# A change to a kernel

A Trainium2 kernel in Tile for eight cores. Each change is traced through the code before it is run; then its result is given, and at the end why.

## The inputs

From the reference program:

~~~python
D_MODEL = 1024
BATCH = 1
SEQ = 256
DEPTH = 2
GRID_W = 64
NA_HEADS = 8
NA_HEAD_DIM = 64
NA_WIDTH = NA_HEADS * NA_HEAD_DIM
NA_KH_MAX = 8
NA_KW = 16
FN_GROUPS = 8
FN_GROUP_DIM = 64
FN_WIDTH = FN_GROUPS * FN_GROUP_DIM
LRU_BLOCKS = 8
LRU_BLOCK_DIM = 64
LRU_WIDTH = LRU_BLOCKS * LRU_BLOCK_DIM
LRU_C = 8.0
CONV_W = 4
CONV_PAD_LEFT = 2
N_BRANCH = 3
BRANCH_WIDTH = 512
SPLITS = [NA_WIDTH, 2 * NA_WIDTH, 3 * NA_WIDTH, 3 * NA_WIDTH + FN_WIDTH,
          3 * NA_WIDTH + FN_WIDTH + LRU_WIDTH, 3 * NA_WIDTH + FN_WIDTH + 2 * LRU_WIDTH]
IN_COLS = 3 * NA_WIDTH + FN_WIDTH + 2 * LRU_WIDTH + N_BRANCH * D_MODEL
D_FF = 3 * D_MODEL
N_EXPERTS = 8
TOP_K = 2
D_FF_EXPERT = D_FF // TOP_K
N_DENSE = (DEPTH + 1) // 2
N_MOE = DEPTH // 2
RMS_EPS = 1e-6
kernel_name = 'hybrid_na_fnet_rglru_moe_encoder'
_drawn_inputs = setup_float32
def setup_float32(seed: int = 0) -> dict:
    key = jax.random.key(0)
    ks = jax.random.split(key, 24)
    f32 = jnp.float32
    def nrm(kk, shape, scale):
        return jax.random.normal(kk, shape, f32) * scale
    a_c = jax.random.uniform(ks[11], (DEPTH, 2, LRU_WIDTH), f32, 0.9, 0.999)
    a_base = a_c ** (1.0 / LRU_C)
    lru_lambda = jnp.log(a_base) - jnp.log1p(-a_base)
    return {
        'x': nrm(ks[0], (BATCH, SEQ, D_MODEL), 1.0),
        'norm_mix_g': 1.0 + nrm(ks[1], (DEPTH, D_MODEL), 0.02),
        'w_in': nrm(ks[2], (DEPTH, D_MODEL, IN_COLS), D_MODEL ** -0.5),
        'b_in': nrm(ks[3], (DEPTH, IN_COLS), 0.02),
        'na_rpb': nrm(ks[4], (DEPTH, NA_HEADS, 2 * NA_KH_MAX - 1, 2 * NA_KW - 1), 0.02),
        'conv_w': nrm(ks[5], (DEPTH, CONV_W, LRU_WIDTH), CONV_W ** -0.5),
        'conv_b': nrm(ks[6], (DEPTH, LRU_WIDTH), 0.02),
        'lru_wa': nrm(ks[7], (DEPTH, 2, LRU_BLOCKS, LRU_BLOCK_DIM, LRU_BLOCK_DIM), LRU_BLOCK_DIM ** -0.5),
        'lru_ba': nrm(ks[8], (DEPTH, 2, LRU_WIDTH), 0.02),
        'lru_wx': nrm(ks[9], (DEPTH, 2, LRU_BLOCKS, LRU_BLOCK_DIM, LRU_BLOCK_DIM), LRU_BLOCK_DIM ** -0.5),
        'lru_bx': nrm(ks[10], (DEPTH, 2, LRU_WIDTH), 0.02),
        'lru_lambda': lru_lambda,
        'w_branch': nrm(ks[12], (DEPTH, N_BRANCH, BRANCH_WIDTH, D_MODEL), BRANCH_WIDTH ** -0.5),
        'w_out': nrm(ks[13], (DEPTH, D_MODEL, D_MODEL), D_MODEL ** -0.5),
        'norm_ffn_g': 1.0 + nrm(ks[14], (DEPTH, D_MODEL), 0.02),
        'ffn_w_gu': nrm(ks[15], (N_DENSE, D_MODEL, 2 * D_FF), D_MODEL ** -0.5),
        'ffn_w_down': nrm(ks[16], (N_DENSE, D_FF, D_MODEL), D_FF ** -0.5),
        'router_w': nrm(ks[17], (N_MOE, D_MODEL, N_EXPERTS), D_MODEL ** -0.5),
        'moe_w_gu': nrm(ks[18], (N_MOE, N_EXPERTS, D_MODEL, 2 * D_FF_EXPERT), D_MODEL ** -0.5),
        'moe_w_down': nrm(ks[19], (N_MOE, N_EXPERTS, D_FF_EXPERT, D_MODEL), D_FF_EXPERT ** -0.5),
        'final_g': 1.0 + nrm(ks[20], (D_MODEL,), 0.02),
    }
def setup_float32(seed=0):
    import zlib
    import numpy as np
    out = dict(_drawn_inputs(seed))
    spreads = {}
    factors = {'na_rpb': 14.599, 'lru_ba': 26.001, 'lru_bx': 7.631, 'final_g': 8.692}
    for name, (base, spread) in spreads.items():
        noise = np.random.default_rng([zlib.crc32(name.encode()), seed]).standard_normal(out[name].shape)
        drawn = base * np.exp(spread * noise) if base else spread * noise
        out[name] = __import__('jax').numpy.asarray(drawn.astype(out[name].dtype))
    for name, factor in factors.items():
        out[name] = (out[name] * factor).astype(out[name].dtype)
    return out
def setup_inputs():
    return {k: jnp.asarray(v).astype(jnp.bfloat16) for k, v in setup_float32(0).items()}
~~~

## The kernel

This version passes the check below. Parts that the changes do not touch are left out, as marked.

~~~python
import contextlib
import numpy as np
import concourse.bass as bass
from concourse import mybir
BF = mybir.dt.bfloat16
F16 = mybir.dt.float16
F32 = mybir.dt.float32
ALU = mybir.AluOpType
AF = mybir.ActivationFunctionType
RG = [list(range(8))]
ALL = ("core_a", "core_b", "hbm")
CAP = 96
def input_shard_spec():
    return {
        "na_rpb": (None, ALL, None, None),
        "conv_w": (None, None, ALL),
        "conv_b": (None, ALL),
        "lru_wa": (None, None, ALL, None, None),
        "lru_wx": (None, None, ALL, None, None),
        "lru_ba": (None, None, ALL),
        "lru_bx": (None, None, ALL),
        "lru_lambda": (None, None, ALL),
# ... lines 23 to 39 left out
    oh = np.zeros((8, 128, 16), np.float32)
# ... lines 41 to 45 left out
def kernel(tc, ins, outs):
    nc = tc.nc
    out = outs[0]
    T = _tables()
    dr = {k: nc.inline_tensor(v, name="tbl_" + k) for k, v in T.items()}
    pid = nc.partition_id()
    with contextlib.ExitStack() as es:
# ... lines 53 to 57 left out
        def W(shape, dt, name, tag=None):
            return wp.tile(shape, dt, name=name, tag=tag or name)
        def S(shape, dt, name, bufs=1, tag=None):
            return ap.tile(shape, dt, name=name, tag=tag or name, bufs=bufs)
        def PS(shape=(128, 512), dt=F32):
            return pp.tile(list(shape), dt, name="bank", tag="bank")
        es.enter_context(tc.manual_schedule(engines={mybir.EngineType.PE, mybir.EngineType.Pool}))
        sy, sc, ve, po, pe = nc.sync, nc.scalar, nc.vector, nc.gpsimd, nc.tensor
        def after(dma, inst):
            tc.add_manual_dep(dma.ins, inst.ins.name,
                              mybir.DependencyInfo(mybir.DependencyClass.Sync, mybir.DependencyReason.DATA))
# ... lines 69 to 71 left out
        ident = W([128, 128], F16, "ident")
        def where(out_, in_, pattern, base, mult, op, fill=0.0):
            po.affine_select(out=out_, in_=in_, pattern=pattern, compare_op=op, fill=fill, base=base, channel_multiplier=mult)
        where(identb[:], one16[:], [[-1, 128]], 0, 1, ALU.is_equal)
# ... lines 76 to 80 left out
        sc.dma_start(out=gn[:], in_=ins["norm_mix_g"].rearrange("l (p s) -> p l s", s=8))
# ... lines 82 to 87 left out
        SEG = {"q": 0, "k": 1, "v": 2, "uf": 3, "ux": 4, "ug": 5}
        PLACE = [("ux", 0), ("q", 2), ("uf", 3), ("k", 4), ("ug", 5), ("v", 6)]
        win = [ins["w_in"][l].rearrange("(p s) c -> p s c", s=8) for l in range(2)]
        def load_wa(l, nm):
            pl = dict(PLACE)[nm]
            return sy.dma_start(out=wa[l][:, :, pl, :], in_=win[l][:, :, bass.ds(pid * 64 + SEG[nm] * 512, 64)])
        def load_wg(l, k):
            return sy.dma_start(out=wg[l][:, :, k, :], in_=win[l][:, :, bass.ds(pid * 128 + 3072 + k * 1024, 128)])
        def load_wb(l):
            wb[l] = W([128, 3, 4, 128], BF, f"wb{l}", tag="wb")
            return sy.dma_start(out=wb[l][:], in_=ins["w_branch"][l].rearrange("k (p s) c -> p k s c", s=4))
        def load_wo(l):
            wo[l] = W([128, 8, 128], BF, f"wo{l}", tag="wo")
            return sy.dma_start(out=wo[l][:], in_=ins["w_out"][l].rearrange("(p s) c -> p s c", s=8))
        cw = W([128, 2, 4], BF, "cw")
        lrp = W([128, 3, 2], BF, "lrp")
        def load_lrp(j, nm):
            po.dma_start(out=lrp[:, j, :], in_=ins[nm].rearrange("l a d -> (a d) l"))
# ... lines 106 to 120 left out
        def load_rb(l):
            return sy.dma_start(out=rb[:, l], in_=bass.AP(rpt, l * 465 + 4 * 31 - 48, [[1, 64], [31, 7], [1, 64]]))
# ... lines 123 to 142 left out
        late = [lambda hf=hf, j=j: sy.dma_start(out=fgu[:, 4 * hf:4 * hf + 4, j, :], in_=v[:, 4 * hf:4 * hf + 4, bass.ds(pid * 384 + j * 3072, 384)])
                for hf in range(2) for j in range(2)]
        lfd = [lambda q=q: sy.dma_start(out=fdn[:, 2 * q:2 * q + 2], in_=fdv[:, 2 * q:2 * q + 2]) for q in range(4)]
        late = [late[0], lfd[0]] + late[1:]
        mgu = W([128, 8, 3072], BF, "mgu")
        mgv = ins["moe_w_gu"][0, 0].rearrange("(p s) c -> p s c", s=8)
        mdv = ins["moe_w_down"][0, 0].rearrange("(i p) c -> p i c", p=128)
# ... lines 150 to 154 left out
        ncds = W([128, 128], F16, "ncds")
        oh = W([128, 2, 8], F32, "oh")
        rw = W([128, 8, 8], BF, "rw")
        fg = W([128, 128], BF, "fg")
        def mgu_load(m, q, b):
            o = b * 1536 + m * 256
            return lambda: sy.dma_start(out=mgu[:, q * 4:q * 4 + 4, o:o + 256], in_=mgv[:, q * 4:q * 4 + 4, o:o + 256])
        late += [lambda: load_rb(1)]
        late += [lambda: sy.dma_start(out=brow[:, 1], in_=ins["b_in"][1:2, 0:3072].rearrange("o (g r) -> o g r", g=6)[:, :, bass.ds(pid * 64, 64)])]
        late += lfd[1:]
        late += [lambda nm=nm: load_wa(1, nm) for nm in ("ux", "q", "uf", "k", "ug", "v")]
        late += [mgu_load(0, 0, 0)]
        late += [lambda k=k: load_wg(1, k) for k in range(3)]
        late += [lambda: load_wb(1), lambda: load_wo(1)]
        late += [lambda: sy.dma_start(out=oh[:].rearrange("p a b -> p (a b)"), in_=dr["oh"][bass.ds(pid, 1)].rearrange("o p e -> (o p) e")),
                 lambda: sy.dma_start(out=rw[:], in_=ins["router_w"][0].rearrange("(p s) e -> p s e", s=8))]
        late += [mgu_load(m, q, b) for m in range(6) for q in range(2) for b in range(2) if m + q + b]
        mdn = []
        def mdn_load(e, i, n):
            def go():
                if e + i == 0:
                    t = [W([128, 6, 1024], BF, "mdna", tag="fgu"), W([128, 3, 1024], BF, "mdnb", tag="fdn"), W([128, 3, 1024], BF, "mdnc", tag="wg0")]
                    mdn.extend([(t[0], i) for i in range(6)] + [(t[1], i) for i in range(3)] + [(t[2], i) for i in range(3)])
                t, j = mdn[i]
                return sy.dma_start(out=t[:, j:j + n, e * 512:e * 512 + 512], in_=mdv[:, i:i + n, e * 512:e * 512 + 512])
            return go
        late += [mdn_load(e, i, n) for e in range(2) for i, n in ((0, 3), (3, 3), (6, 3), (9, 2), (11, 1))]
        late += [lambda: sy.dma_start(out=fg[:], in_=ins["final_g"][bass.ds(pid * 128, 128)].rearrange("(o c) -> o c", o=1).to_broadcast([128, 128]))]
        def release(n, inst):
            for _ in range(n):
                if late:
                    after(late.pop(0)(), inst)
# ... lines 187 to 198 left out
        def behind(second, first):
            tc.add_manual_dep(second.ins, first.ins.name,
                              mybir.DependencyInfo(mybir.DependencyClass.NoSync, mybir.DependencyReason.DATA))
        turn = [0]
        st = {}
        def entry(*dsts):
            turn[0] += 1
            cm = tc.collective(replica_groups=RG, shared_outs=list(dsts), sems=len(dsts), stream=("even", "odd")[turn[0] % 2])
            return cm, cm.__enter__()
        def bcast(*jobs, entered=None):
            cm, cc = entered or entry(*[j[0] for j in jobs])
            incs = []
            for i, (dst, src, pattern, sizes, form) in enumerate(jobs):
                incs.append(cc.remote_dma_broadcast_einops(dst, src, remote_sem=cc.sems[i], sizes=sizes, **{form: pattern}))
            for i, j in enumerate(jobs):
                cc.wait_inc(cc.sems[i], incs[i], acquire=[j[0]])
            cm.__exit__(None, None, None)
        def r_pow(ms, ims):
            rc = S([128, 2], F32, "rc")
            po.tensor_tensor(rc[:], ms[:], half[:], ALU.pow)
            return ms, rc, ims
        def r_diag(ms, rc, want_rms):
            dr_ = S([128, 2, 128], F16, "dr")
            for h in range(2):
                st["dr"] = ve.tensor_scalar(dr_[:, h, :], ident[:], rc[:, h:h + 1], None, ALU.mult)
            if not want_rms:
                return dr_, None
            rm_ = S([128, 2], F32, "rmsc")
            ve.tensor_tensor(rm_[:], ms[:], rc[:], ALU.mult)
            dm = S([128, 2, 128], F16, "dm")
            for h in range(2):
                st["dm"] = ve.tensor_scalar(dm[:, h, :], ident[:], rm_[:, h:h + 1], None, ALU.mult)
            return dr_, dm
        def r_spread(dr_):
            pr = PS()
            pe.matmul(pr[:, 0:256], one16[:], dr_[:].rearrange("p a b -> p (a b)"), start=True, stop=True)
            r = S([128, 256], F32, "r")
            sc.activation(r[:], pr[:, 0:256], AF.Copy)
            return pr, r
        def scaled(hown, gcol):
            hg = S([128, 256], F32, "hg")
            po.tensor_scalar(hg[:], hown[:], gcol[0], None, ALU.mult)
            return hg
        def residual(pds, hown, hg, gcol, n, mm, busy, meanwhile=None):
            hn = S([128, 256], F32, "hown", bufs=2)
            sso = S([128, 2], F32, "sso")
            xg = S([128, 2, 8, 128], F16, "xg", bufs=2)
            pss = PS()
            jobs = []
            sqs = []
            for t in range(2):
                mm(t)
                tok = slice(t * 128, t * 128 + 128)
                x16 = S([128, 128], F16, f"x16{t}", bufs=2)
                ix = ve.scalar_tensor_tensor(x16[:], pds[t][:, 0:128], gcol[1], hg[:, tok], ALU.mult, ALU.add)
                behind(ve.scalar_tensor_tensor(hn[:, tok], pds[t][:, 0:128], 0.5, hown[:, tok], ALU.mult, ALU.add), ix)
                sq = S([128, 128], BF, f"sqo{t}")
                isq = sc.activation(sq[:], hn[:, tok], AF.Square)
                sqs.append(sq)
                jobs.append((xg[:, t], x16[:], "R (d s) f -> S (R d) s f", {"s": 8}, "repeat"))
            fill(busy, 4)
            fill(x16[:], 2, 128)
            for t in range(2):
                pe.matmul(pss[:, t:t + 1], sqs[t][:], ones[:, 0:1], start=True, stop=True)
            release(n, isq)
            ve.tensor_scalar(sso[:], pss[:, 0:2], 1.0 / 1024, 1e-6 / 8, ALU.mult, ALU.add)
            ssa = S([128, 8, 2], F32, "ssa")
            jobs.append((ssa[:], sso[:], "R p f -> S p R f", None, "repeat"))
            bcast(*jobs)
            if meanwhile is not None:
                meanwhile()
                fill(x16[:], 2, 128)
            else:
                fill(x16[:], 12, 128)
            ms = S([128, 2], F32, "ms")
            ims = ve.tensor_reduce(ms[:], ssa[:].rearrange("p r h -> p h r"), axis=mybir.AxisListType.X, op=ALU.add)
            return xg, r_pow(ms, ims), hn
        scrap = pw.tile([128, 512], F32, name="scrap")
        def fill(src, n, w=256):
            for _ in range(n):
                pe.matmul(scrap[:, 0:w], ident[0:src.shape[0], :], src, start=True, stop=True)
        def mixer(l, xg, rcs, st, gcol, n0, n1, n2, n3, hook):
            w = wa[l]
            ms, rc, _ = rcs
            def half(ps, c0, t):
                for s in range(8):
                    lh = w[:, s, c0:c0 + 2, :].rearrange("p a b -> p (a b)")
                    i_ = pe.matmul(ps[:, t * 128:t * 128 + 128], lh, xg[:, t, s, :], start=(t == 0 and s == 0), stop=False)
                return i_
            def whole(ps, c0):
                for s in range(8):
                    lh = w[:, s, c0:c0 + 2, :].rearrange("p a b -> p (a b)")
                    i_ = pe.matmul(ps[:, 0:256], lh, xg[:, :, s, :], start=(s == 0), stop=False)
                return i_
            def close(ps, c0):
                lh = brep[:, l, c0:c0 + 2, :].rearrange("p a b -> p (a b)")
                for h in range(2):
                    pe.matmul(ps[:, h * 128:h * 128 + 128], lh, dm[:, h, :], start=False, stop=(h == 1))
            def value(h):
                for s in range(8):
                    pe.matmul(pv[:, h, 0:64], xg[:, h, s, :], w[:, s, 6, :], start=(h == 0 and s == 0), stop=False)
            def close_value():
                for h in range(2):
                    pe.matmul(pv[:, h, 0:64], dm[:, h, :], brep[:, l, 6, :], start=False, stop=(h == 1))
            def conv():
                pc = PS()
                for h, sl, fl in ((0, slice(2, 258), slice(0, 64)), (1, slice(256, 0, -1), slice(64, 128))):
                    ve.tensor_tensor(uxp[fl, sl], p3[fl, 0:256], r[fl], ALU.mult)
                for t in range(4):
                    pe.matmul(pc[:, 0:256], dg[:, l, t, :], uxp[:, t:t + 256], start=(t == 0), stop=(t == 3))
                return pc
# ... lines 310 to 313 left out
            if l == 0:
                drd, dm = rr0
                prep_bias(0)
                spin(6)
                release(n0, whole(p3, 0))
                pr, r = r_spread(drd)
                spin(3)
# ... lines 321 to 325 left out
                hook(1)
            else:
                release(n0, half(p3, 0, 0))
                half(p1, 2, 0)
                half(p3, 0, 1)
# ... lines 331 to 343 left out
            def gates_in():
                for j in range(2):
                    pe.matmul(prr[:, j, :], bd[:, j, l, :], c[:], start=True, stop=True)
            def scores():
                for qt in range(2):
                    pe.matmul(pS[:, qt, :], qf[0:64, qt * 128:qt * 128 + 128], kg[0:64, :], start=True, stop=True)
            if l == 0:
# ... lines 351 to 356 left out
                scores()
            else:
                ve.tensor_tensor(qf[:], p1[:, 0:256], r[:], ALU.mult)
                ve.tensor_tensor(kg[:], p2[:, 0:256], r[:], ALU.mult)
# ... lines 361 to 370 left out
            u2 = S([128, 256], F32, "u2")
            sc.activation(u2[64:128], u, AF.Square, scale=0.044715 ** 0.5)
            tr = S([128, 256], F32, "tr")
            sc.activation(tr[:], prr[:, 0, :], AF.Tanh, scale=0.5, bias=lbh[:, 1, l:l + 1])
            a = S([128, 256], F32, "a")
            a2 = S([128, 256], F32, "a2")
            z = S([128, 256], F32, "z")
            iz = ve.tensor_scalar(z[:], tr[:], 1.0, nsp4[:, l:l + 1], ALU.add, ALU.mult)
            def decay():
                ia = sc.activation(a[:], z[:], AF.Exp)
                po.tensor_tensor(a2[:], a[:], a[:], ALU.mult)
                return ia
# ... lines 383 to 390 left out
            for qt in range(2):
                j = 2 - 2 * qt
                ism = ve.tensor_tensor_reduce(sm[:, qt, :], pS[:, qt, :], bias8[:, l, j:j + 4, :].rearrange("p a b -> p (a b)"), 1.0, -3e38, ALU.add, ALU.max, mx[:, qt:qt + 1])
                if qt:
                    behind(ism, inm)
                inm = ve.tensor_scalar(nm[:, qt:qt + 1], mx[:, qt:qt + 1], -0.125, None, ALU.mult)
                iex = sc.activation(pr_[:, qt, :], sm[:, qt, :], AF.Exp, scale=0.125, bias=nm[:, qt:qt + 1], accum_out=sums[:, qt:qt + 1])
            behind(iz, inm)
            iu2 = ve.scalar_tensor_tensor(u2[64:128], u2[64:128], 1.0, u, ALU.add, ALU.mult)
            th = S([128, 256], F32, "th")
            if l:
                ia = decay()
                behind(ia, iex)
                iex = ia
            ith = sc.activation(th[:], z[:], AF.Tanh, scale=-1.0)
            behind(ith, iex)
            tg = S([128, 256], F32, "tg")
            gl = S([128, 256], F32, "gl")
            itg = sc.activation(tg[64:128], u2[64:128], AF.Tanh, scale=0.7978845608028654)
            behind(itg, ith)
            po.tensor_tensor(gl[64:128], tg[64:128], u, ALU.mult)
            po.tensor_tensor(gl[64:128], gl[64:128], u, ALU.add)
            ti = S([128, 256], F32, "ti")
            behind(sc.activation(ti[:], prr[:, 1, :], AF.Tanh, scale=0.5, bias=lbh[:, 2, l:l + 1]), itg)
            pA = PS((128, 2, 256))
            for j, tail in enumerate((cds, ncds)):
                pe.matmul(pA[:, j, 0:128], qf[64:128, 0:128], cds[64:128, :], start=True, stop=False)
                pe.matmul(pA[:, j, 0:128], qf[64:128, 128:256], tail[64:128, :], start=False, stop=True)
# ... lines 419 to 423 left out
            def gate(k, pg=None, span=range(8)):
                pg = pg or PS()
                for s in span:
                    pe.matmul(pg[:, 0:256], wg[l][:, s, k, :], xg[:, :, s, :], start=(s == 0), stop=(s == 7))
                return pg, lambda: ve.tensor_tensor(gs[:, k, :], pg[:, 0:256], r[:], ALU.mult)
            _, gate0 = gate(0)
            p16 = S([128, 2, 256], F16, "p16")
# ... lines 431 to 453 left out
            mul = S([128, 256], F32, "mul")
            imul = sc.activation(mul[:], om[:], AF.Sqrt, scale=0.25)
            warm = S([1, 1], F32, "warm")
            iw = sc.activation(warm[:], cbf[0:1, 0:1], AF.Tanh)
            behind(iw, imul)
            _, gate1 = gate(1, pg1, range(2, 8))
# ... lines 460 to 469 left out
            hs = S([128, 256], F16, "hs")
            release(1, ibt)
            ihs = ve.tensor_tensor_scan(hs[:], a[:], bt[:], 0.0, ALU.mult, ALU.add)
            ig1 = gate1()
# ... lines 474 to 479 left out
            iyc = ve.tensor_tensor(yc[64:128], pH[64:128, 0:256], gl[64:128], ALU.mult)
            release(n1, iyc)
            behind(gate2(), iyc)
            st["yc"] = iyc
            hook(2)
            bcast((yAB[:, 0], yab[0:64], "R (d s) f -> S (R d) s f", {"s": 4}, "repeat"),
                  (yAB[:, 1], yab[64:128], "R (d s) f -> S (R d) s f", {"s": 4}, "repeat"),
                  (yC[:], yc[64:128], "R (d s) f -> S (R d) s f", {"s": 4}, "repeat"), entered=ent)
            hg = scaled(st["hown"], gcol())
            gt = S([128, 3, 256], F16, "gt")
            for k in range(3):
                behind(sc.activation(gt[:, k, :], gs[:, k, :], AF.Tanh, scale=0.5, bias=bgh[:, l, k:k + 1]), iw)
            fill(hs[:], 4)
            pk = [PS((128, 4, 128)) for t in range(2)]
            pk2 = [PS() for t in range(2)]
# ... lines 495 to 497 left out
            def branch(t, k):
                for s in range(4):
                    rhs = yC[:, s, toks[t]] if k == 2 else yAB[:, k, s, toks[t]]
                    dst = pk2[t][:, 0:128] if k == 2 else pk[t][:, k, :]
                    pe.matmul(dst, wb[l][:, k, s, :], rhs, start=(s == 0), stop=(s == 3))
            for t in range(2):
# ... lines 504 to 507 left out
            def gated(t):
                return ve.scalar_tensor_tensor(m[:, t, 0:2], gt[:, 0:2, toks[t]], 1.0, pk[t][:, 0:2, :], ALU.add, ALU.mult)
            def gated2(t):
                return ve.scalar_tensor_tensor(m[:, t, 2], gt[:, 2, toks[t]], 1.0, pk2[t][:, 0:128], ALU.add, ALU.mult)
            def add(t, k):
                return ve.tensor_tensor(m[:, t, 0, :], m[:, t, 0, :], m[:, t, k, :], ALU.add)
            im = gated(0)
            for step in (lambda: gated(1), lambda: add(0, 1), lambda: gated2(0), lambda: add(1, 1), lambda: add(0, 2), lambda: gated2(1), lambda: add(1, 2)):
                nxt = step()
                behind(nxt, im)
                im = nxt
            jobs = [(mall[:, t], m[:, t, 0, :], "R (d s) f -> S (R d) s f", {"s": 8}, "repeat") for t in range(2)]
            release(n2, im)
            bcast(*jobs)
            fill(m[:, 0, 0, :], 20, 128)
            pds = [PS() for t in range(2)]
            def mm(t):
                for s in range(8):
                    pe.matmul(pds[t][:, 0:128], wo[l][:, s, :], mall[:, t, s, :], start=(s == 0), stop=(s == 7))
            return residual(pds, st["hown"], hg, gcol(), n3, mm, hs[:])
        ssum = S([128, 2], F32, "ssum")
        sqj = S([128, 1024], BF, "sqj", tag="part")
        sqk = S([128, 1024], BF, "sqk", tag="mall")
        isq = sc.activation(sqj[:], xt[:, 0, :], AF.Square, accum_out=ssum[:, 0:1])
        ve.tensor_tensor_reduce(sqk[:], xt[:, 1, :], xt[:, 1, :], 1.0, 0.0, ALU.mult, ALU.add, ssum[:, 1:2])
        ms0 = S([128, 2], F32, "ms")
        rcs0 = r_pow(ms0, ve.tensor_scalar(ms0[:], ssum[:], 1.0 / 1024, 1e-6, ALU.mult, ALU.add))
        xg = S([128, 2, 8, 128], F16, "xg", bufs=2)
        def spin(n):
            for _ in range(n):
                pe.matmul(scrap[:, 0:128], ones[:], ones[:], start=True, stop=True)
        spin(24)
        SB = ((0, 1, 2), (3, 4, 5), (6, 7))
        pxs = [PS((128, 4, 2, 128), BF) for _ in SB]
        for h in range(2):
            for px, ss_ in zip(pxs, SB):
                for k, s in enumerate(ss_):
                    pe.transpose(px[:, k, h, :], xt[:, h, s:1024:8], identb[:])
        spin(2)
        for b, (px, ss_) in enumerate(zip(pxs, SB)):
            for k, s in enumerate(ss_):
                if b == 0 or s == 6:
                    behind(sc.activation(xg[:, :, s, :], px[:, k], AF.Copy, scale=gnf[:, s:s + 1]), isq)
                else:
                    ie = ve.tensor_scalar(xg[:, :, s, :], px[:, k], gnf[:, s:s + 1], None, ALU.mult)
                    behind(ie, rcs0[2])
                    if s == 5:
# ... lines 555 to 559 left out
        def softplus_head():
            ve.scalar_tensor_tensor(ab[:], lrp[:, 0, :], -1.0, lrp[:, 0, :], ALU.mult, ALU.min)
            ve.tensor_scalar(sp4[:], lrp[:, 0, :], -4.0, 0.0, ALU.mult, ALU.max)
            ew = W([128, 2], F32, "ew")
            sc.activation(ew[:], ab[:], AF.Exp)
            den = W([128, 2], F32, "den")
            behind(ve.tensor_scalar(den[:], ew[:], 2.0, None, ALU.add), st["dm"])
            return ew, den
        def softplus_tail(ew, den):
            ve.reciprocal(den[:], den[:])
            ve.tensor_tensor(sv[:], ew[:], den[:], ALU.mult)
            s2 = W([128, 2], F32, "s2")
            ve.tensor_tensor(s2[:], sv[:], sv[:], ALU.mult)
            poly = W([128, 2], F32, "poly")
            ve.tensor_scalar(poly[:], s2[:], 1.0 / 13, None, ALU.mult)
            for cc in (11, 9, 7, 5, 3):
                ve.scalar_tensor_tensor(poly[:], poly[:], 1.0 / cc, s2[:], ALU.add, ALU.mult)
            ve.scalar_tensor_tensor(poly[:], poly[:], 1.0, sv[:], ALU.add, ALU.mult)
            ve.scalar_tensor_tensor(sp4[:], poly[:], 8.0, sp4[:], ALU.mult, ALU.add)
            ve.tensor_scalar(nsp4[:], sp4[:], -1.0, None, ALU.mult)
# ... lines 580 to 585 left out
        def make_dg(l, eng):
            return eng.tensor_tensor(dg[:, l], ident[:].rearrange("p (o c) -> p o c", o=1).to_broadcast([128, 4, 128]),
                                     cwf[:, l, :].rearrange("p (t o) -> p t o", o=1).to_broadcast([128, 4, 128]), ALU.mult)
# ... lines 589 to 599 left out
        def prep_bias(l):
            pb = PS()
            for nm, pl in PLACE + [("ux", 1)]:
                pe.matmul(pb[:, pl * 64:pl * 64 + 64], ones[0:1, :], brow[0:1, l, SEG[nm], :], start=True, stop=True)
            sc.activation(brep[:, l].rearrange("p a b -> p (a b)"), pb[:, 0:448], AF.Copy)
        def prep_rpb(l):
            prb = PS((128, 8, 64))
            for h in range(2):
                pe.matmul(prb[h * 64:h * 64 + 64, 0:6, :].rearrange("p a b -> p (a b)"), flip[:], rb[:, l, 1 - h:7 - h, :].rearrange("p a b -> p (a b)"), start=True, stop=True)
            ve.scalar_tensor_tensor(bias8[:, l], prb[:, 0:6, :], 8.0, msk[:].rearrange("p (o c) -> p o c", o=1).to_broadcast([128, 6, 64]), ALU.mult, ALU.add)
        gow = W([128, 2, 2], F32, "gow")
        goh = W([128, 2, 2], F32, "goh")
        def hook0(i):
            if i == 0:
# ... lines 614 to 619 left out
                po.tensor_scalar(ncds[:], cds[:], -1.0, None, ALU.mult)
            elif i == 1:
                prep_rpb(0)
            else:
                hown = S([128, 256], F32, "hown", bufs=2)
                px = PS((128, 4, 256), BF)
                for h in range(2):
                    pe.transpose(px[:, 0, h * 128:h * 128 + 128], xt[:, h, bass.ds(pid * 128, 128)], identb[:])
                behind(ve.tensor_copy(hown[:], px[:, 0, :]), st["yc"])
                po.tensor_copy(gow[:], gor[:])
                po.tensor_scalar(goh[:], gor[:], 0.5, None, ALU.mult)
                po.tensor_scalar(bgh[:], bgr[:], 0.5, None, ALU.mult)
                st["hown"] = hown
        xg, rcs, hown = mixer(0, xg, rcs0, st, lambda: (gow[:, 0, 0:1], goh[:, 0, 0:1]), 1, 2, 3, 8, hook0)
        ms, rc, _ = rcs
        acts = []
        jobs = []
        pgu = {}
        for i in range(3):
            pgu[i] = [PS((128, 2, 256)) for _ in range(1 + i // 2)]
            for t in range(2):
                for j in range(2):
                    for s in range(8):
                        if i == 0:
                            pe.matmul(pgu[0][0][:, j, t * 128:t * 128 + 128], fgu[:, s, j, i:384:3], xg[:, t, s, :],
                                      start=(t == 0 and j == 0 and s == 0), stop=(t == 1 and j == 1 and s == 7))
                        elif i == 2:
                            pe.matmul(pgu[2][t][:, j, 0:128], fgu[:, s, j, i:384:3], xg[:, t, s, :],
                                      start=(j == 0 and s == 0), stop=(j == 1 and s == 7))
                        elif t:
                            pe.matmul(pgu[1][0][:, j, :], fgu[:, s, j, i:384:3], xg[:, :, s, :],
                                      start=(j == 0 and s == 0), stop=(j == 1 and s == 7))
            if i == 0:
                pr, r = r_spread(r_diag(ms, rc, False)[0])
                where(lt[:], one16[:], [[1, 128]], 0, -1, ALU.is_gt)
                gcol = (gow[:, 1, 1:2], goh[:, 1, 1:2])
                hg = scaled(hown, gcol)
                po.iota(iota[:], pattern=[[1, 288]], base=0, channel_multiplier=0, allow_small_or_imprecise_dtypes=True)
            gu = S([128, 2, 256], F16, "gu", bufs=2)
            tg = S([128, 256], F16, "tgf", bufs=2)
            gg = S([128, 256], F16, "gg", bufs=2)
            act = S([128, 256], F16, f"act{i}")
            aall = S([128, 8, 256], F16, f"aall{i}", tag=("part", "rcv", "mall")[i])
            acts.append(aall)
            for tok in ((slice(0, 256),) if i < 2 else (slice(0, 128), slice(128, 256))):
                n = tok.stop - tok.start
                igu = ve.tensor_tensor(gu[:, :, tok], pgu[i][tok.start // 128][:, :, 0:n], r[:, tok].rearrange("p (o c) -> p o c", o=1).to_broadcast([128, 2, n]), ALU.mult)
                if i or tok.start:
                    behind(igu, im)
                sc.activation(tg[:, tok], gu[:, 0, tok], AF.Tanh, scale=0.5)
                ve.scalar_tensor_tensor(gg[:, tok], tg[:, tok], 1.0, gu[:, 0, tok], ALU.add, ALU.mult)
                im = ve.tensor_tensor(act[:, tok], gg[:, tok], gu[:, 1, tok], ALU.mult)
                jobs.append((aall[:, :, tok], act[:, tok], "R p f -> S p R f", None, "repeat"))
        release(2, im)
        bcast(*jobs)
        st["dr"] = im
        pds = [PS() for t in range(2)]
        def down(i, t):
            for s in range(8):
                pe.matmul(pds[t][:, 0:128], fdn[:, s, i, :], acts[i][:, s, t * 128:t * 128 + 128], start=(i == 0 and s == 0), stop=(i == 2 and s == 7))
        down(0, 0)
        down(0, 1)
        down(1, 0)
        def mm(t):
            if t:
                down(1, 1)
            down(2, t)
        def next_layer():
            prep_bias(1)
            prep_rpb(1)
            behind(make_dg(1, ve), im)
            behind(ve.tensor_copy(wa[1][:, :, 1, :], wa[1][:, :, 0, :]), im)
        xg, rcs, hown = residual(pds, hown, hg, gcol, 11, mm, acts[1][:, 0, :], next_layer)
        st["hown"] = hown
        xg, rcs, hown = mixer(1, xg, rcs, st, lambda: (gow[:, 0, 1:2], goh[:, 0, 1:2]), 0, 3, 2, 2, lambda i: None)
        ms, rc, ims = rcs
        pl = [PS() for h in range(2)]
        xtok = S([128, 2, 8, 128], F16, "xtok", tag="yAB")
        m8 = S([128, 2, 8], F32, "m8")
        lo = S([128, 2, 8], F32, "lo")
        own = S([128, 2], F32, "own")
        for h in range(2):
            for s in range(8):
                im = pe.matmul(pl[h][:, 0:8], xg[:, h, s, :], rw[:, s, :], start=(s == 0), stop=(s == 7))
            for q in range(2):
                pt = PS((128, 4, 256), F16)
                for s in range(4):
                    pe.transpose(pt[:, s, 0:128], xg[:, h, 4 * q + s, :], ident[:])
                if not (h and q):
                    sc.activation(xtok[:, h, 4 * q:4 * q + 4], pt[:, :, 0:128], AF.Copy)
            ve.tensor_tensor_reduce(lo[:, h, :], pl[h][:, 0:8], oh[:, h, :], 1.0, 0.0, ALU.mult, ALU.add, own[:, h:h + 1])
            imx = ve.max(m8[:, h, :], pl[h][:, 0:8])
            if h:
                behind(imx, ims)
        release(99, im)
        mk = S([128, 2], F16, "mk")
        ve.tensor_tensor(mk[:], own[:], m8[:, :, 1], ALU.is_ge)
        ppos = PS()
        pe.matmul(ppos[:, 0:1], lt[:], mk[:, 0:1], start=True, stop=True)
        pe.matmul(ppos[:, 1:2], lt[:], mk[:, 1:2], start=True, stop=False)
        pe.matmul(ppos[:, 1:2], ones[:], mk[:, 0:1], start=False, stop=True)
        pe.matmul(ppos[:, 2:3], ones[:], mk[:, 0:1], start=True, stop=False)
        pe.matmul(ppos[:, 2:3], ones[:], mk[:, 1:2], start=False, stop=True)
        fill(xg[:, 0, 0:2, :].rearrange("p a b -> p (a b)"), 10)
        pos = S([128, 2], F32, "pos")
        ve.tensor_copy(pos[:], ppos[:, 0:2])
        cnt = S([1, 1], mybir.dt.int32, "cnt")
        ve.tensor_copy(cnt[:], ppos[0:1, 2:3])
        rm = S([128, 2], F32, "rm")
        ve.tensor_tensor(rm[:], rc[:], mk[:], ALU.mult)
        d = S([128, 2], F32, "d")
        def combine():
            behind(ve.tensor_scalar(d[:], own[:], 2.0, None, ALU.mult), st["pg"])
            ve.tensor_tensor(d[:], d[:], m8[:, :, 0], ALU.subtract)
            ve.tensor_tensor(d[:], d[:], m8[:, :, 1], ALU.subtract)
            ve.tensor_tensor(d[:], d[:], rc[:], ALU.mult)
            sc.activation(d[:], d[:], AF.Tanh, scale=0.5)
            ve.tensor_scalar(d[:], d[:], 0.25, 0.25, ALU.mult, ALU.add)
            ve.tensor_tensor(d[:], d[:], mk[:], ALU.mult)
        def gather(c0):
            pg = S([128, 2, CAP], F16, "pg")
            for h in range(2):
                ipg = ve.tensor_scalar(pg[:, h, :], iota[:, c0:c0 + CAP], ppos[:, h:h + 1] if c0 == 0 else pos[:, h:h + 1], rm[:, h:h + 1], ALU.is_equal, ALU.mult)
            if c0 == 0:
                behind(ve.tensor_copy(xtok[:, 1, 4:8], pt[:, :, 0:128]), ipg)
                st["pg"] = ipg
            xsel = S([128, 8, CAP], F16, "xsel")
            for b in range(2):
                pxs = PS((128, 4, 128))
                for s4 in range(4):
                    s = 4 * b + s4
                    for h in range(2):
                        pe.matmul(pxs[:, s4, 0:CAP], xtok[:, h, s, :], pg[:, h, :], start=(h == 0), stop=(h == 1))
                if b:
                    sc.activation(xsel[:, 4:8, :], pxs[:, :, 0:CAP], AF.Copy)
                else:
                    ve.tensor_copy(xsel[:, 0:4, :], pxs[:, :, 0:CAP])
            return xsel
        def scatter_matrix(c0, tag="pct"):
            pcw = S([128, 2, CAP], F16, "pcw")
            ppc = PS((128, 1024), F16)
            for h in range(2):
                ve.tensor_scalar(pcw[:, h, :], iota[:, c0:c0 + CAP], pos[:, h:h + 1], d[:, h:h + 1], ALU.is_equal, ALU.mult)
                pe.transpose(ppc[0:CAP, h * 128:h * 128 + 128], pcw[:, h, :], ident[:])
            pct = S([128, 256], F16, "pct", tag=tag)
            ve.tensor_copy(pct[0:CAP], ppc[0:CAP, 0:256])
            return pct
        def expert_up(xsel, tag="ae"):
            ae = S([128, 12, CAP], F16, "ae", tag=tag)
            for m in range(6):
                pm = PS((128, 4, 128))
                for j in range(4):
                    col = (j // 2) * 1536 + m * 256 + (j % 2) * 128
                    for s in range(8):
                        pe.matmul(pm[:, j, 0:CAP], mgu[:, s, col:col + 128], xsel[:, s, :], start=(s == 0), stop=(s == 7))
                t = S([128, 2, CAP], F16, "te", bufs=2)
                sc.activation(t[:], pm[:, 0:2, 0:CAP], AF.Tanh, scale=0.5)
                g2 = S([128, 2, CAP], F16, "g2", bufs=2)
                ve.scalar_tensor_tensor(g2[:], t[:], 1.0, pm[:, 0:2, 0:CAP], ALU.add, ALU.mult)
                ve.tensor_tensor(ae[:, 2 * m:2 * m + 2, :], g2[:], pm[:, 2:4, 0:CAP], ALU.mult)
            return ae
        def expert_down(ae, pct, put):
            pys = [PS() for _ in range(4)]
            yes = []
            def col(e, span):
                for i in span:
                    t, j = mdn[i]
                    for q in range(2):
                        o = e * 512 + q * 256
                        pe.matmul(pys[2 * e + q][0:CAP, 0:256], ae[:, i, :], t[:, j, o:o + 256], start=(i == 0), stop=(i == 11))
            def evict(e):
                for q in range(2):
                    ye = S([128, 256], F16, f"ye{q}", bufs=2)
                    if q:
                        ve.tensor_copy(ye[0:CAP], pys[2 * e + q][0:CAP, 0:256])
                    else:
                        sc.activation(ye[0:CAP], pys[2 * e + q][0:CAP, 0:256], AF.Copy)
                    yes.append(ye)
            def spread(e):
                for h in range(2):
                    for q in range(2):
                        pq = PS()
                        pe.matmul(pq[:, 0:256], pct[0:CAP, h * 128:h * 128 + 128], yes[2 * e + q][0:CAP], start=True, stop=True)
                        put(4 * e + 2 * q, h, q, pq[:, 0:256].rearrange("p (a b) -> p a b", b=128))
            col(0, range(12))
            evict(0)
            col(1, range(6))
            spread(0)
            col(1, range(6, 12))
            evict(1)
            spread(1)
        xsel = gather(0)
        combine()
        h16 = S([128, 256], F16, "h16")
        po.tensor_copy(h16[:], hown[:])
        zo = S([128, 2, 128], F16, "zo")
        for h in range(2):
            pe.matmul(scrap[:, h * 128:h * 128 + 128], h16[:, h * 128:h * 128 + 128], ident[:], start=(h == 0), stop=(h == 1))
        sc.activation(zo[:].rearrange("p h d -> p (h d)"), scrap[:, 0:256], AF.Copy)
        ae = expert_up(xsel)
        pct = scatter_matrix(0)
        parts = [S([128, 8, 128], F16, f"parts{h}") for h in range(2)]
        rcms = S([128, 2, 8, 128], F16, "rcm", tag="rcv")
        def put_copy(a, h, q, src):
            if q:
                sc.activation(parts[h][:, a:a + 2, :], src, AF.Copy)
            else:
                ve.tensor_copy(parts[h][:, a:a + 2, :], src)
        ET = mybir.EngineType
        n_own = nc.values_load(cnt[0:1, 0:1], engines=[ET.PE, ET.Activation, ET.DVE, ET.Pool, ET.SP], min_val=0, max_val=256)
        def put_add(a, h, q, src):
            ve.tensor_tensor(parts[h][:, a:a + 2, :], src, parts[h][:, a:a + 2, :], ALU.add)
        with tc.If(n_own > CAP, preferred_fallthrough_block=False) as arm:
            expert_down(ae, pct, put_copy)
            for c0 in (CAP, 2 * CAP):
                xs_ = gather(c0)
                pct_ = scatter_matrix(c0, "pct2")
                ae_ = expert_up(xs_, "ae2")
                expert_down(ae_, pct_, put_add)
            pad = PS()
            for _ in range(40):
                pe.matmul(pad[:, 0:128], ident[:], ident[:], start=True, stop=True)
        with arm.Else():
            expert_down(ae, pct, put_copy)
        zall = S([128, 2, 8, 128], F16, "zall", tag="mall")
        zsa = [S([128, 8, 1], F32, f"zsa{h}") for h in range(2)]
        ov = out[0].rearrange("(h p) f -> h p f", h=2)
        fin = S([128, 2, 8, 128], BF, "fin", tag="yAB")
        halves = range(2)
        cm, cc = entry(*[rcms[:, h] for h in halves], *[zsa[h][:] for h in halves], *[zall[:, h] for h in halves])
        def send(k, h, dst, src, **form):
            return cc.remote_dma_broadcast_einops(dst, src, remote_sem=cc.sems[2 * k + h], **form)
        got = [send(0, h, rcms[:, h], parts[h][:], rearrange="R p S f -> S p R f") for h in halves]
        gots, gotz = [], []
        for h in halves:
            rc_ = rcms[:, h]
            cc.wait_inc(cc.sems[h], got[h], acquire=[rc_])
            zt = S([128, 4, 128], F16, f"zt{h}")
            z = S([128, 128], F16, f"z{h}")
            ve.tensor_tensor(zt[:], rc_[:, 0:4, :], rc_[:, 4:8, :], ALU.add)
            ve.tensor_tensor(zt[:, 0:2], zt[:, 0:2], zt[:, 2:4], ALU.add)
            ve.tensor_tensor(zt[:, 0], zt[:, 0], zt[:, 1], ALU.add)
            ve.tensor_tensor(z[:], zt[:, 0], zo[:, h], ALU.add)
            zs = S([128, 1], F32, f"zs{h}")
            zz = S([128, 128], F32, f"zz{h}")
            zf = S([128, 128], F16, f"zf{h}")
            sc.activation(zz[:], z[:], AF.Square, scale=1.0 / 32, accum_out=zs[:])
            ve.tensor_tensor(zf[:], z[:], fg[:], ALU.mult)
            gots.append(send(1, h, zsa[h][:], zs[:], repeat="R p f -> S p R f"))
            gotz.append(send(2, h, zall[:, h], zf[:], repeat="R p f -> S p R f"))
        zr = S([128, 2], F32, "zr")
        zm = S([128, 2], F32, "zm")
        zj = S([128, 2, 8], F32, "zj")
        for h in halves:
            cc.wait_inc(cc.sems[2 + h], gots[h], acquire=[zsa[h][:]])
            ve.tensor_tensor_reduce(zj[:, h, :], zsa[h][:, :, 0], ones[:, 0:8], 1.0, 1e-6, ALU.mult, ALU.add, zm[:, h:h + 1])
            po.tensor_tensor(zr[:, h:h + 1], zm[:, h:h + 1], half[:, 0:1], ALU.pow)
        for h in halves:
            cc.wait_inc(cc.sems[4 + h], gotz[h], acquire=[zall[:, h]])
            ve.tensor_scalar(fin[:, h, 0:6], zall[:, h, 0:6], zr[:, h:h + 1], None, ALU.mult)
            sc.activation(fin[:, h, 6:8], zall[:, h, 6:8], AF.Copy, scale=zr[:, h:h + 1])
            sy.dma_start(out=ov[h, :, 0:768], in_=fin[:, h, 0:6].rearrange("p r d -> p (r d)"))
            sc.dma_start(out=ov[h, :, 768:1024], in_=fin[:, h, 6:8].rearrange("p r d -> p (r d)"))
        cm.__exit__(None, None, None)
~~~

## The check

Each version is built for the chip and then run in the instruction-level simulator with its race detector on. The run must end, and the outputs must be finite and agree with the reference within bounds. A version can fail by a data race, a semaphore race, a deadlock, NaN or inf, wrong values, a read of memory that it has not written, or a refusal by the build. The simulator fills memory that was never written with NaN and refuses most reads of bytes that still belong to an earlier tile. Tile gives a tile its slot at its first write; tiles of one tag take their slots in the order in which the code first writes them, while other ready work may be reordered; a deadlock over slots is found when the kernel is built. The race detector takes semaphore waits and drains, with what follows from them, as order. Queue order serves between TensorE's matmuls and transposes, except in the row-tile case below; on another engine it does not order a compute instruction's write after an earlier compute instruction's read, whatever the distance. It also counts as data races, when nothing orders them, two engines on one PSUM bank and 32-partition quadrant, reads included; two matmuls from different row tiles of one tiling mode into one bank and quadrant; and two Pool instructions in which different Q7 cores both read or both write the same 16 partitions, the cores being counted from each operand's start partition. A wait on an engine's compute instruction covers its earlier compute instructions. Most reads of SBUF or PSUM bytes last written under another tensor's name are refused, padding included.

## Change 1, to the kernel above

~~~diff
--- before.py
+++ after.py
@@ -691,7 +691,7 @@
             behind(ve.tensor_copy(wa[1][:, :, 1, :], wa[1][:, :, 0, :]), im)
         xg, rcs, hown = residual(pds, hown, hg, gcol, 11, mm, acts[1][:, 0, :], next_layer)
         st["hown"] = hown
-        xg, rcs, hown = mixer(1, xg, rcs, st, lambda: (gow[:, 0, 1:2], goh[:, 0, 1:2]), 0, 3, 2, 2, lambda i: None)
+        xg, rcs, hown = mixer(1, xg, rcs, st, lambda: (gow[:, 0, 1:2], goh[:, 0, 1:2]), 0, 3, 2, 99, lambda i: None)
         ms, rc, ims = rcs
         pl = [PS() for h in range(2)]
         xtok = S([128, 2, 8, 128], F16, "xtok", tag="yAB")
@@ -700,18 +700,17 @@
         own = S([128, 2], F32, "own")
         for h in range(2):
             for s in range(8):
-                im = pe.matmul(pl[h][:, 0:8], xg[:, h, s, :], rw[:, s, :], start=(s == 0), stop=(s == 7))
+                pe.matmul(pl[h][:, 0:8], xg[:, h, s, :], rw[:, s, :], start=(s == 0), stop=(s == 7))
             for q in range(2):
                 pt = PS((128, 4, 256), F16)
                 for s in range(4):
                     pe.transpose(pt[:, s, 0:128], xg[:, h, 4 * q + s, :], ident[:])
                 if not (h and q):
                     sc.activation(xtok[:, h, 4 * q:4 * q + 4], pt[:, :, 0:128], AF.Copy)
-            ve.tensor_tensor_reduce(lo[:, h, :], pl[h][:, 0:8], oh[:, h, :], 1.0, 0.0, ALU.mult, ALU.add, own[:, h:h + 1])
-            imx = ve.max(m8[:, h, :], pl[h][:, 0:8])
+            ilo = ve.tensor_tensor_reduce(lo[:, h, :], pl[h][:, 0:8], oh[:, h, :], 1.0, 0.0, ALU.mult, ALU.add, own[:, h:h + 1])
+            ve.max(m8[:, h, :], pl[h][:, 0:8])
             if h:
-                behind(imx, ims)
-        release(99, im)
+                behind(ilo, ims)
         mk = S([128, 2], F16, "mk")
         ve.tensor_tensor(mk[:], own[:], m8[:, :, 1], ALU.is_ge)
         ppos = PS()
@@ -720,11 +719,9 @@
         pe.matmul(ppos[:, 1:2], ones[:], mk[:, 0:1], start=False, stop=True)
         pe.matmul(ppos[:, 2:3], ones[:], mk[:, 0:1], start=True, stop=False)
         pe.matmul(ppos[:, 2:3], ones[:], mk[:, 1:2], start=False, stop=True)
-        fill(xg[:, 0, 0:2, :].rearrange("p a b -> p (a b)"), 10)
+        fill(xg[:, 0, 0:2, :].rearrange("p a b -> p (a b)"), 6)
         pos = S([128, 2], F32, "pos")
-        ve.tensor_copy(pos[:], ppos[:, 0:2])
         cnt = S([1, 1], mybir.dt.int32, "cnt")
-        ve.tensor_copy(cnt[:], ppos[0:1, 2:3])
         rm = S([128, 2], F32, "rm")
         ve.tensor_tensor(rm[:], rc[:], mk[:], ALU.mult)
         d = S([128, 2], F32, "d")
@@ -741,7 +738,10 @@
             for h in range(2):
                 ipg = ve.tensor_scalar(pg[:, h, :], iota[:, c0:c0 + CAP], ppos[:, h:h + 1] if c0 == 0 else pos[:, h:h + 1], rm[:, h:h + 1], ALU.is_equal, ALU.mult)
             if c0 == 0:
-                behind(ve.tensor_copy(xtok[:, 1, 4:8], pt[:, :, 0:128]), ipg)
+                ixt = ve.tensor_copy(xtok[:, 1, 4:8], pt[:, :, 0:128])
+                behind(ixt, ipg)
+                behind(ve.tensor_copy(cnt[:], ppos[0:1, 2:3]), ixt)
+                behind(ve.tensor_copy(pos[:], ppos[:, 0:2]), ixt)
                 st["pg"] = ipg
             xsel = S([128, 8, CAP], F16, "xsel")
             for b in range(2):
@@ -750,10 +750,10 @@
                     s = 4 * b + s4
                     for h in range(2):
                         pe.matmul(pxs[:, s4, 0:CAP], xtok[:, h, s, :], pg[:, h, :], start=(h == 0), stop=(h == 1))
-                if b:
-                    sc.activation(xsel[:, 4:8, :], pxs[:, :, 0:CAP], AF.Copy)
-                else:
-                    ve.tensor_copy(xsel[:, 0:4, :], pxs[:, :, 0:CAP])
+                    if s % 4 == 1:
+                        sc.activation(xsel[:, s - 1:s + 1, :], pxs[:, s4 - 1:s4 + 1, 0:CAP], AF.Copy)
+                    elif s % 4 == 3:
+                        ve.tensor_copy(xsel[:, s - 1:s + 1, :], pxs[:, s4 - 1:s4 + 1, 0:CAP])
             return xsel
         def scatter_matrix(c0, tag="pct"):
             pcw = S([128, 2, CAP], F16, "pcw")
@@ -768,10 +768,12 @@
             ae = S([128, 12, CAP], F16, "ae", tag=tag)
             for m in range(6):
                 pm = PS((128, 4, 128))
-                for j in range(4):
-                    col = (j // 2) * 1536 + m * 256 + (j % 2) * 128
-                    for s in range(8):
-                        pe.matmul(pm[:, j, 0:CAP], mgu[:, s, col:col + 128], xsel[:, s, :], start=(s == 0), stop=(s == 7))
+                for b in range(4 if m == 0 else 1):
+                    w = 8 if m else 2
+                    for j in range(4):
+                        col = (j // 2) * 1536 + m * 256 + (j % 2) * 128
+                        for s in range(b * w, b * w + w):
+                            pe.matmul(pm[:, j, 0:CAP], mgu[:, s, col:col + 128], xsel[:, s, :], start=(j == 0 and s == 0), stop=(j == 3 and s == 7))
                 t = S([128, 2, CAP], F16, "te", bufs=2)
                 sc.activation(t[:], pm[:, 0:2, 0:CAP], AF.Tanh, scale=0.5)
                 g2 = S([128, 2, CAP], F16, "g2", bufs=2)
@@ -850,21 +852,27 @@
         def send(k, h, dst, src, **form):
             return cc.remote_dma_broadcast_einops(dst, src, remote_sem=cc.sems[2 * k + h], **form)
         got = [send(0, h, rcms[:, h], parts[h][:], rearrange="R p S f -> S p R f") for h in halves]
-        gots, gotz = [], []
+        gots, gotz, zq = [], [], []
         for h in halves:
             rc_ = rcms[:, h]
             cc.wait_inc(cc.sems[h], got[h], acquire=[rc_])
             zt = S([128, 4, 128], F16, f"zt{h}")
             z = S([128, 128], F16, f"z{h}")
-            ve.tensor_tensor(zt[:], rc_[:, 0:4, :], rc_[:, 4:8, :], ALU.add)
-            ve.tensor_tensor(zt[:, 0:2], zt[:, 0:2], zt[:, 2:4], ALU.add)
-            ve.tensor_tensor(zt[:, 0], zt[:, 0], zt[:, 1], ALU.add)
-            ve.tensor_tensor(z[:], zt[:, 0], zo[:, h], ALU.add)
+            zops = [ve.tensor_tensor(zt[:], rc_[:, 0:4, :], rc_[:, 4:8, :], ALU.add),
+                    ve.tensor_tensor(zt[:, 0:2], zt[:, 0:2], zt[:, 2:4], ALU.add),
+                    ve.tensor_tensor(zt[:, 0], zt[:, 0], zt[:, 1], ALU.add),
+                    ve.tensor_tensor(z[:], zt[:, 0], zo[:, h], ALU.add)]
             zs = S([128, 1], F32, f"zs{h}")
             zz = S([128, 128], F32, f"zz{h}")
             zf = S([128, 128], F16, f"zf{h}")
             sc.activation(zz[:], z[:], AF.Square, scale=1.0 / 32, accum_out=zs[:])
-            ve.tensor_tensor(zf[:], z[:], fg[:], ALU.mult)
+            zops.append(ve.tensor_tensor(zf[:], z[:], fg[:], ALU.mult))
+            zq.append(zops)
+            if h:
+                a, b = zq
+                order = [a[2], b[0], a[3], b[1], a[4], b[2]]
+                for first, second in zip(order, order[1:]):
+                    behind(second, first)
             gots.append(send(1, h, zsa[h][:], zs[:], repeat="R p f -> S p R f"))
             gotz.append(send(2, h, zall[:, h], zf[:], repeat="R p f -> S p R f"))
         zr = S([128, 2], F32, "zr")
~~~

### Trace

1. The hunks in order:
- The second mixer gets n3 = 99 and `release(99, im)` goes: the rest of `late` (mgu, mdn, fg loads on SP) is now tied to residual's `isq`.
- Router: `im` is no longer taken, and `ilo` instead of `imx` goes behind `ims`.
- `fill` 10 to 6 on `scrap`; the `pos` and `cnt` copies move into `gather(0)`, behind `ixt`.
- `gather`: four two-plane evictions of `pxs` into `xsel`, ACT then DVE per bank.
- `expert_up`: for m = 0 the s loop is cut in four, outside j; `start` and `stop` become once per bank.
- Tail: the DVE adds of the two halves get an interleaving chain of `behind` edges.

2. Released loads. The visible list holds 5 fgu/fdn entries, 2 for rb and brow, 3 fdn, 6 wa, 1 mgu, 3 wg, 2 for wb and wo, 2 for oh and rw, 23 mgu, 10 mdn, 1 fg: 58. Visible releases before the last residual: 1+1+2+3+8 = 15 in the first mixer, 2 in the FFN, 11 in its residual, then 0+1+3+2 = 6: 34. So `oh` and `rw` (23rd and 24th) were out already, and the remaining 24 are mgu pieces, mdn and fg. Lines left out may add entries or releases, but the order of pops is unchanged.

3. Can an early mdn load overwrite live data or wait for ever? `mdna` takes tag "fgu", `mdnb` "fdn", `mdnc` "wg0". The last fgu reads are the FFN matmuls, the last fdn reads are `down(2, t)`, and layer 0's gates read wg0 in the first mixer. All stand on PE before the second mixer, so each slot frees without anything later. `isq` needs only `hn`, which needs `mm(t)`. The loads depend on nothing the SP queue must carry later. Tile's slot releases order the DMA write after those reads. `if late` bounds the 99 loop. Closed.

4. Is `im` needed by a later line? `next_layer` reads it, but residual calls it before this point, while it still holds the FFN instruction. No printed later line reads `im` or `imx`. `ims` is the tensor_reduce of the last residual, and `ilo` is a later DVE instruction, so the edge points forward. `ve.max` loses only a scheduling edge; it still waits on `pl[h]` by data.

5. Moved `pos` and `cnt`. Who reads them first? `gather(0)` uses `ppos[:, h:h+1]`; `pos` is taken only for c0 = 96 and 192, in the If arm. `scatter_matrix(0)` reads `pos` after `gather(0)` in the code, and `values_load(cnt[0:1, 0:1])` comes later still. Both tiles are written in full by `gather(0)`, under their own names. `ppos[0:1, 2:3]` was written by the two ones-matmuls. Operands are VectorE reads of PSUM with SBUF outputs, legal and unchanged.

6. Bank lifetime: `ppos` and the last `pt` now live until `ixt`, `cnt`, `pos`. Could the two `pxs` banks wait on them in a circle? `ixt` reads transposes issued before `ppos`, and `ipg` reads `ppos`, `iota` and `rm`. None of these copies needs a later bank. `pl[0]`, `pl[1]` and three `pt` tiles free from lo, max and the ACT copies, also without later banks. The bank count is in a left-out line; no dependency cycle exists among the printed ones.

7. Evictions. For b = 0, s4 = 0 and 1 fill planes 0 and 1; at s = 1 ACT copies `xsel[:, 0:2]` from `pxs[:, 0:2, 0:96]`; s4 = 2 and 3 follow, and at s = 3 DVE copies `xsel[:, 2:4]`. For b = 1, s = 5 gives `xsel[:, 4:6]` from planes 0:2, and s = 7 gives `xsel[:, 6:8]` from planes 2:4. All eight planes are covered.

8. Is ACT reading the bank while PE writes plane 2? The Trainium skill's PSUM page makes that a collision even at disjoint columns. Tile tracks dependencies within a tensor by bank and serializes two engines on it, so the s4 = 2 matmul waits for the ACT copy. DVE's copy then waits for the s4 = 3 matmul, which followed the ACT copy, so the two readers are ordered too. The start at s4 = 2 clears bits, not bytes, and planes 0 and 1 are finished groups. Only speed is lost.

9. `expert_up`, m = 0: w = 2, so b = 0 runs j = 0..3 with s = 0, 1; b = 1 runs s = 2, 3; b = 3 ends with s = 6, 7. Would the open groups destroy one another? `start` is true only at j = 0, s = 0, in the first trip. It clears the whole 2 KiB bank on all four quadrants, since lhsT has 128 columns. At j = 1, s = 0 the bits of columns 128..223 are clear, so it overwrites; s = 1 adds. In b = 1 every plane adds, including j = 0, as no second start occurs. This is the skill's idiom of `first_mm` on the first matmul only, with disjoint columns. PE is under manual schedule, so issue keeps this order.

10. For m = 1..5, w = 8 and b = 0 give s = 0..7 for each j, 32 matmuls, again with one start. Bits of the preceding user of the bank are cleared by it. `stop` falls on the last matmul, j = 3, s = 7. Columns 96..127 of each plane are never read: the readers take `0:CAP`. Values agree.

11. Tail chain: order is a2, b0, a3, b1, a4, b2. So b0 follows a2, a3 follows b0, b1 follows a3, a4 follows b1, b2 follows a4. Data gives a0, a1, a2, a3, a4 and the same for b. Merged: a0, a1, a2, b0, a3, b1, a4, b2, b3, b4. No cycle on DVE. An edge whose target was traced earlier than its source has a printed precedent in `behind(iz, inm)`, so the form is accepted.

12. Could a3 waiting on b0 hang across cores? b0 needs half 1 from every core. Both `got` sends stand before the loop and read only `parts`, so no core's half 1 depends on its a3. Within one core, `send(1, 0)` is traced before `wait_inc(cc.sems[1])` and now needs a3, hence b0. If that wait and that send sat in order on one queue, this would be a circle. The printed lines do not place the wait on any engine, and the Trainium skill does not say. This remains a risk, not a finding.

13. Do the NoSync edges loosen any data order? They only add order. z and zf still follow zt by tracking, `sc.activation` still reads z after a3, and sends read `zs` and `zf` as before. Names `a`, `b`, `order`, `first`, `second` overwrite nothing read later; `mgu_load` took its b as a parameter.

14. Weighing: split accumulation and bank sharing close; the loads close by slot release. The riskiest new access is ACT reading `pxs[:, 0:2]` with PE still to write the bank, closed by Tile's bank tracking of that one tile. The remaining doubt is a deadlock from `behind(a[3], b[0])`, resting on where `wait_inc` is placed. The forecast is a pass.

Verdict before the run: it passes the check (chance of passing: 69 in 100).

### Result

The version deadlocked.

~~~text
concourse.bass_interp.DeadlockException: Deadlock detected!
Core 0, ins I-2629, InstTensorTensor from kernel.py::864 deadlocked waiting for instruction I-2640, InstTensorTensor from kernel.py::861 to start in instruction I-2629
Core 0, ins I-2633, InstActivation from kernel.py::868 deadlocked waiting for instruction I-2629, InstTensorTensor from kernel.py::864 to complete in instruction I-2633
Core 0, ins I-2634, InstTensorTensor from kernel.py::869 deadlocked waiting for instruction I-2629, InstTensorTensor from kernel.py::864 to complete in instruction I-2634
Core 0, ins I-2634, InstTensorTensor from kernel.py::869 deadlocked waiting for instruction I-2641, InstTensorTensor from kernel.py::862 to start in instruction I-2634
Core 0, ins I-2635, InstRemoteDMABroadcastHostgenTriggerAnt from kernel.py::853 deadlocked waiting for instruction I-2633, InstActivation from kernel.py::868 to complete in instruction I-2635
Core 0, ins I-2636, InstRemoteDMABroadcastHostgenTriggerAnt from kernel.py::853 deadlocked waiting for instruction I-2634, InstTensorTensor from kernel.py::869 to complete in instruction I-2636
Core 0, ins I-2636, InstRemoteDMABroadcastHostgenTriggerAnt from kernel.py::853 deadlocked waiting for instruction I-2635, InstRemoteDMABroadcastHostgenTriggerAnt from kernel.py::853 to start in instruction I-2636
Core 0, ins I-2637, InstRemoteWaitInc from kernel.py::858 deadlocked waiting for instruction I-2636, InstRemoteDMABroadcastHostgenTriggerAnt from kernel.py::853 to start in instruction I-2637
Core 0, ins I-2640, InstTensorTensor from kernel.py::861 deadlocked waiting for instruction I-2637, InstRemoteWaitInc from kernel.py
~~~

## Trying a fix

Step 12 found this circle. I-2629 (864, a3) needs I-2640 (861, b0), which needs I-2637 (858), half 1's wait record. That is placed behind I-2635 and I-2636 (853), half 0's sends, whose sources need I-2629. Announcing both waits before either send breaks it.

~~~diff
--- before.py
+++ after.py
@@ -855,6 +855,7 @@
         gots, gotz, zq = [], [], []
         for h in halves:
+            cc.wait_inc(cc.sems[h], got[h], acquire=[rcms[:, h]])
+        for h in halves:
             rc_ = rcms[:, h]
-            cc.wait_inc(cc.sems[h], got[h], acquire=[rc_])
             zt = S([128, 4, 128], F16, f"zt{h}")
             z = S([128, 128], F16, f"z{h}")
~~~

Half 1's wait then follows only the two `got` sends and half 0's wait, none of which needs a3. So b0 can start, then a3, then half 0's sends. The DVE chain stays without a cycle, and sources, counts and buffers are unchanged. The remaining risk is a race or a wrong value that the deadlock hid, in the split accumulation or the early loads; both traced clean, so a pass is likely. Chance of passing: 86 in 100.

The patched version passed the check.

The run confirms that the circle is gone with the whole `order` chain kept; nothing was run on a chip. The patch cures the fault for the check and gives up no part of the change. Half 0's sends now stand behind half 1's announcement, which executes nothing. The later waits, on `cc.sems[2 + h]` and `cc.sems[4 + h]`, stand behind every send, and no printed send depends on a reader of the buffers that they acquire, so no other printed place needs mending. No hunk was tested alone.

## Why change 1 failed

The deciding rule comes from the message: one collective's sends and announced waits are ordered as traced, to the start of each. Here `wait_inc` executes nothing and holds no engine, but its acquired readers still follow the announcement in that order, so the circle exists while instructions are being ordered.

Before the change, half 0's `z` and `zf` needed nothing of half 1, so half 0's sends could take their place ahead of half 1's announcement.

On a chip. The build stops while the instructions are being ordered, so no program exists and nothing reaches a chip.

The trace in hindsight. Step 12 drew the right circle and then left it as a mere risk: "The printed lines do not place the wait on any engine". The engine was the wrong question. What mattered was whether the announcement keeps its place behind the collective's earlier sends, and the message shows that it does. The printed code does not state the rule that keeps the order. The trace left it open and still gave 69. Step 14's forecast of a pass is false, and so is its ranking: the riskiest addition was the edge `behind(a[3], b[0])`, not the read of `pxs[:, 0:2]`.

Step 11's merged list is a legal order for VectorE alone. Its "No cycle on DVE" left out the sends and the wait between `a[3]` and `b[0]`.

Step 12's point that peers' half 1 does not depend on their own `a[3]` is right about data, but the circle is within one core. The counts of step 2 hold for the printed lines: 58 entries, 34 released earlier, 24 left. The patched version passed with the early loads, the split accumulation and the shared banks in place, which agrees with steps 3, 8 and 9.

To carry over. When an added order edge makes an early instruction wait for a reader of a later `wait_inc` buffer, check that no send of the same collective traced before that wait depends on the early instruction, by data or by an order edge, since the announcement is ordered behind that send.
